# A change to a kernel

A Trainium2 kernel in raw Bass. Each change is traced through the code before it is run; then its result is given, and at the end why.

## The inputs

From the reference program:

~~~python
D_MODEL = 1024
BATCH = 1
SEQ = 256
DEPTH = 1
DEC_BATCH = 8
DEC_SEQ = 1
PAST_LEN = 2048
PAGE_SIZE = 128
HG_HEADS = 8
HG_KEY = 128
HG_VAL = D_MODEL // HG_HEADS
HG_KW = HG_HEADS * HG_KEY
HG_VW = HG_HEADS * HG_VAL
HG_CHUNK = 32
POOL_WINDOWS = (2, 4, 8, 16)
POOL_GROUPS = 4
POOL_W = D_MODEL
POOL_GW = POOL_W // POOL_GROUPS
POOL_BUF = 15
N_EXPERTS = 32
TOP_K = 4
D_FF = D_MODEL
SWIGLU_LIMIT = 7.0
SWIGLU_ALPHA = 1.702
MOE_BLOCK = 128
PLE_DIM = 256
EPS = 1e-6
IN_COLS = 2 * HG_KW + 2 * HG_VW + POOL_W + 2 * D_MODEL
kernel_name = "hgrn2_pool_gated_moe_ple_step"
_drawn_inputs = setup_inputs
def setup_inputs(seed: int = 0) -> dict:
    key = jax.random.key(seed)
    ks = iter(jax.random.split(key, 32))
    def nrm(shape, scale):
        return scale * jax.random.normal(next(ks), shape, jnp.float32)
    def gain(shape):
        return 1.0 + nrm(shape, 0.05)
    return {
        "x_prompt": nrm((BATCH, SEQ, D_MODEL), 1.0),
        "x_sample": nrm((DEC_BATCH, DEC_SEQ, D_MODEL), 1.0),
        "p_prompt": nrm((DEPTH, BATCH, SEQ, PLE_DIM), 1.0),
        "p_sample": nrm((DEPTH, DEC_BATCH, DEC_SEQ, PLE_DIM), 1.0),
        "state_hgrn": nrm((DEPTH, DEC_BATCH, HG_HEADS, HG_KEY, HG_VAL), 0.5),
        "state_pool": nrm((DEPTH, DEC_BATCH, POOL_BUF, POOL_W), 1.0),
        "g_mix": gain((DEPTH, D_MODEL)),
        "w_in": nrm((DEPTH, D_MODEL, IN_COLS), D_MODEL ** -0.5),
        "hg_lb_logits": nrm((DEPTH + 1, HG_KW), 0.1),
        "hg_norm": gain((DEPTH, HG_VAL)),
        "w_pool": nrm((DEPTH, POOL_GROUPS, POOL_GW, POOL_GW), POOL_GW ** -0.5),
        "pool_scale": gain((DEPTH, POOL_W)),
        "w_out": nrm((DEPTH, D_MODEL, D_MODEL), D_MODEL ** -0.5),
        "g_ffn": gain((DEPTH, D_MODEL)),
        "w_router": nrm((DEPTH, D_MODEL, N_EXPERTS), D_MODEL ** -0.5),
        "b_router": nrm((DEPTH, N_EXPERTS), 0.01),
        "w_gate": nrm((DEPTH, N_EXPERTS, D_MODEL, D_FF), D_MODEL ** -0.5),
        "b_gate": nrm((DEPTH, N_EXPERTS, D_FF), 0.01),
        "w_up": nrm((DEPTH, N_EXPERTS, D_MODEL, D_FF), D_MODEL ** -0.5),
        "b_up": nrm((DEPTH, N_EXPERTS, D_FF), 0.01),
        "w_down": nrm((DEPTH, N_EXPERTS, D_FF, D_MODEL), D_FF ** -0.5),
        "b_down": nrm((DEPTH, N_EXPERTS, D_MODEL), 0.01),
        "g_ple": gain((DEPTH, D_MODEL)),
        "w_ple_gate": nrm((DEPTH, D_MODEL, D_MODEL), D_MODEL ** -0.5),
        "w_ple_proj": nrm((DEPTH, PLE_DIM, D_MODEL), PLE_DIM ** -0.5),
        "g_final": gain((D_MODEL,)),
    }
def setup_inputs(seed=0):
    import zlib
    import numpy as np
    out = dict(_drawn_inputs(seed))
    spreads = {}
    factors = {'b_gate': 8.0, 'b_up': 8.0, 'b_down': 8.0, 'g_ple': 7.31}
    for name, (base, spread) in spreads.items():
        noise = np.random.default_rng([zlib.crc32(name.encode()), seed]).standard_normal(out[name].shape)
        drawn = base * np.exp(spread * noise) if base else spread * noise
        out[name] = __import__('jax').numpy.asarray(drawn.astype(out[name].dtype))
    for name, factor in factors.items():
        out[name] = (out[name] * factor).astype(out[name].dtype)
    return out
~~~

## The kernel

This version passes the check below. Parts that the changes do not touch are left out, as marked.

~~~python
from contextlib import ExitStack
import numpy as np
import concourse.bass as bass
from concourse import mybir
F32 = mybir.dt.float32
I32 = mybir.dt.int32
U32 = mybir.dt.uint32
ALU = mybir.AluOpType
ACT = mybir.ActivationFunctionType
AX_X = mybir.AxisListType.X
P = 128
D = 1024
SEQ = 256
NS = 8
T = SEQ + NS
TS = (P, P, NS)
NT = len(TS)
ORD = (2, 0, 1)
KD = D // P
# ... lines 20 to 24 left out
NE = 32
TOPK = 4
CAP = 64
NBLK = -(-T // CAP)
NTAB = NBLK * NE + 2
# ... lines 30 to 33 left out
HALF = 512
PLE = 256
GRAN = 2048
NGRAN = 3 * D * D // (P * GRAN)
RING = 16
PAIRS = NE // 2
PER = 2
# ... lines 41 to 93 left out
def build(nc, x_prompt, x_sample, p_prompt, p_sample, state_hgrn, state_pool, g_mix, w_in,
# ... lines 95 to 100 left out
    drain_count, before = {}, {}
    seen, last = {"a": 0, "v": 0}, {}
    for name, bank, e in jobs:
        seen[e] += 1
        drain_count[name] = seen[e]
        before[name] = last.get(bank)
        last[bank] = name
    with ExitStack() as ctx:
        def sem(name):
            return ctx.enter_context(nc.semaphore(name))
        arena = ctx.enter_context(nc.sbuf_tensor("arena", [P, 53208], F32))
        bank = [ctx.enter_context(nc.psum_tensor(f"bank{n}", [P, HALF], F32)) for n in range(8)]
        at = [0]
        def take(floats):
            at[0] += floats
            assert at[0] <= 53208, at[0]
            return at[0] - floats
        def view(start, floats, rows=P):
            return arena[0:rows, start:start + floats]
        R = take(NGRAN * GRAN)
        X = take(3 * D)
        HT = take(KD * T)
# ... lines 123 to 128 stand in the diff
        ident = view(take(P), P)
        MASKS = take(P)
# ... lines 131 to 137 stand in the diff
        wr = view(take(KD * NE), KD * NE).rearrange("p (k e) -> p k e", k=KD)
        LB = take(8)
# ... lines 140 to 155 stand in the diff
        eps = view(take(1), 1)
        flag = view(take(1), 1, 1).bitcast(I32)
# ... lines 158 to 163 left out
        def rows3(start):
            return view(start, 3 * D).rearrange("p (t d) -> p t d", t=3)
# ... lines 166 to 168 left out
        hT = heads(HT)
# ... lines 170 to 191 left out
        mT = heads(HG + 8256)
        htok = rows3(V)
# ... lines 194 to 207 stand in the diff
        xT_e = view(G12, D)
# ... lines 209 to 215 stand in the diff
        oh = view(HT + 6 * NTAB + 3 * P, 3 * P).rearrange("p (t c) -> p t c", t=3)
        esel = view(HT + 6 * NTAB + 6 * P, P)
        eis = view(HT + 6 * NTAB + 7 * P, NTAB)
        iota = view(take(P), P)
# ... lines 220 to 224 left out
        lg, msk, wdn = (small(NE) for _ in range(3))
# ... lines 226 to 228 left out
        ssum, rsum = small(1), small(1)
# ... lines 230 to 237 stand in the diff
        xT = heads(V + HALF)
        pgs = rows3(HG)
        yout = rows3(HG + 3072)
        sq = view(TMP, D)
        filled = sem("bank_filled")
# ... lines 243 to 251 left out
        ld = {n: sem(f"{n}_loaded") for n in names}
        s_rows = sem("normalised_rows_ready")
# ... lines 254 to 276 left out
        s_oh = sem("token_selectors_ready")
        s_ohw = sem("weighted_selectors_ready")
        s_used = sem("granule_used")
        s_gr = [sem(f"granule{g}_loaded") for g in range(RING)]
        s_twin = [sem(f"two_places{g}_loaded") for g in range(RING // 2)]
        s_half = [sem(f"first_half_of_last_piece{n}_loaded") for n in range(2)]
        s_ple = [sem(f"embedding_gate_weights{g}_loaded") for g in range(4)]
        s_yh = sem("first_half_of_last_output_in_psum")
        s_yhs = sem("first_half_of_last_output_in_sbuf")
# ... lines 286 to 288 left out
        s_pooled = sem("pooled_rows_ready")
# ... lines 290 to 302 left out
        s_ys = sem("expert_output_in_sbuf")
# ... lines 304 to 312 stand in the diff
        s_dloop = sem("vector_step_in_expert")
# ... lines 314 to 324 left out
        def fill_done(ins, name):
            ins.then_inc(filled, 1)
        def wait_filled(eng, name):
            eng.wait_ge(filled, order[name] + 1)
        def wait_drained(eng, name):
            eng.wait_ge(drained[drainer[name]], drain_count[name])
        def drain_done(ins, name):
            ins.then_inc(drained[drainer[name]], 1)
        def job_bank(name):
            return bank[jobs[order[name]][1]]
        def lanes(t):
            return slice(0, TS[t])
        def toks(t):
            return slice(t * P, t * P + TS[t])
        def every_fourth(a):
# ... lines 340 to 345 stand in the diff
            return range(2 if t < 2 else 4)
        def cols(t, n):
            return halves(n) if t < 2 else slice(n * 256, (n + 1) * 256)
        def piece(name):
            _, t, n = name
            return job_bank(name)[:, :] if t < 2 else job_bank(name)[32 * n:32 * n + NS, 0:256]
# ... lines 352 to 359 left out
        def turned_bank(name, dst, copy):
            _, t, half = name
            n = TS[t]
            ks_ = slice(4 * half, 4 * half + 4) if t < 2 else slice(0, KD)
# ... lines 364 to 371 stand in the diff
        @block.sync
        def _(sp):
            for t in range(2):
                sp.dma_start(x[:, t, :], x_prompt[0, toks(t), :]).then_inc(s_x[t], 16)
            wi = w_in[0].rearrange("(k p) n -> p k n", p=P)
            for c, (_, col) in enumerate(W_CHUNKS):
                if c >= NSLOT:
                    wait_filled(sp, last_use[c - NSLOT])
                for n in range(4 if c == 0 else 0):
                    ks_ = slice(2 * n, 2 * n + 2)
                    sp.dma_start(w_slot[0][:, ks_], wi[:, ks_, col:col + HALF]).then_inc(s_w0[n], 16)
# ... lines 383 to 389 stand in the diff
            def load_first(at_, used):
                sp.wait_ge(s_used, used)
                if at_ in early:
                    sp.dma_start(early[at_], source(at_, 0)).then_inc(s_early[at_], 16)
                else:
                    sp.dma_start(gran[place_of(at_)], source(at_, 0)).then_inc(s_gr[place_of(at_)], 16)
# ... lines 396 to 400 left out
            def load_experts(i, e, ats=range(2 * NGRAN * PER)):
                for at_ in ats:
                    sp.wait_ge(s_used, 2 * NGRAN * i + at_ + 3)
                    sp.dma_start(gran[at_ % RING], source(at_, e)).then_inc(s_gr[at_ % RING], 16)
            def load_ple(blocks):
# ... lines 406 to 412 stand in the diff
                for n, (dst, src) in enumerate(((y_prompt[0, toks(0), :], yout[:, 0, :]),
# ... lines 414 to 420 left out
                    sp.dma_start(dst, src).then_inc(s_out, 16)
                sp.wait_ge(s_out, 16 * (4 * r + 4))
            wait_filled(sp, ("o", 1, 1))
            sp.dma_start(wpool, w_pool[0].rearrange("g (k p) n -> p g k n", p=P)).then_inc(ld["wpool"], 16)
            sp.wait_ge(s_stst, 16)
# ... lines 426 to 446 stand in the diff
            load_twins(PAIRS - PER, NE - 2 * PER, NGRAN)
            load_experts(PAIRS - PER, NE - 2 * PER, range(2 * NGRAN, 2 * NGRAN * PER - 2))
# ... lines 449 to 464 left out
        def _(pool):
            chain = [0]
            def step(ins):
                chain[0] += 1
                ins.then_inc(s_pool, 1)
                pool.wait_ge(s_pool, chain[0])
# ... lines 471 to 492 left out
            for g, w in enumerate(WINDOWS):
# ... lines 494 to 499 left out
                                        pattern=[[-BUF, 8]], channel_multiplier=1))
# ... lines 501 to 506 stand in the diff
            wait_drained(pool, ("q", H - 1))
# ... lines 508 to 522 left out
            pool.dma_start(bufrows[0:NS * BUF], rows_of).then_inc(ld["bufrows"], 16)
            pool.dma_start(new_hgrn_prompt[0, 0].rearrange("h k v -> k h v"), state[NCH]).then_inc(s_stst, 16)
# ... lines 525 to 533 stand in the diff
                pool.dma_start(bias_gu[rows], (b_gate, b_up)[r // 2][0][:, halves(r % 2)]).then_inc(ld["bias"], 16)
                pool.dma_start(bias_dd[rows], b_down[0][:, halves(r % 2)]).then_inc(ld["bdown"], 16)
# ... lines 536 to 542 left out
            for r in range(4):
                rows = slice(r * NE, (r + 1) * NE)
# ... lines 545 to 550 stand in the diff
                    s = stat[lanes(t), 8 + t:9 + t]
                    step(pool.tensor_scalar(s, s, EPS, None, ALU.add))
                    pool.tensor_tensor(s, s, power[lanes(t)], ALU.pow).then_inc(s_r3, 1)
# ... lines 554 to 568 left out
        def _(pe):
# ... lines 570 to 584 left out
            def turn_rows(tag, src, ready, n_used=0, tiles=range(NT)):
                for t in tiles:
                    pe.wait_ge(*ready(t))
                    for half in range(2 if t < 2 else 1):
# ... lines 589 to 595 stand in the diff
                        wait_drained(pe, (tag, t, half))
# ... lines 597 to 643 left out
            for t, half in ((0, 0), (0, 1), (1, 0), (1, 1), (2, 0)):
                pe.wait_ge(s_rows, t + 1)
# ... lines 646 to 654 stand in the diff
            for h in range(4):
# ... lines 656 to 663 left out
            for kind in ("q", "f"):
                for h in range(4 if kind == "q" else 0, H):
# ... lines 666 to 668 left out
                    for k in range(KD):
                        ins = pe.matmul(job_bank((kind, h))[:, 0:T],
# ... lines 671 to 682 stand in the diff
            fill_done(ins, ("gf",))
# ... lines 684 to 822 left out
            def merge_product(half, ks):
                name = ("x1", 1, half)
                for k in ks:
                    if k == 0:
                        begin(name)
                    ins = pe.matmul(job_bank(name)[:, :], mT[:, k, toks(1)], wout[:, k, halves(half)],
# ... lines 829 to 837 stand in the diff
                name, n = ("xq", t, half), TS[t]
                begin(name)
# ... lines 840 to 846 stand in the diff
                fill_done(ins, name)
# ... lines 848 to 858 left out
            pe.wait_ge(ld["wr"], 16)
# ... lines 860 to 863 left out
# ... lines 864 to 870 stand in the diff
# ... lines 871 to 896 left out
            def turn_weights():
                pe.wait_ge(s_rt, 4)
                begin(("wT",))
                for t in range(NT):
                    for r in range(4):
                        ins = pe.matmul(bank[5][r * NE:(r + 1) * NE, toks(t)], wdn[lanes(t), t, :],
                                        ident[lanes(t), lanes(t)], start=True, stop=True, tile_position=(0, r * NE))
# ... lines 904 to 910 stand in the diff
                    pe.matmul(bank[4 + k % 4][:, toks(t)], x[lanes(t), t, k * P:(k + 1) * P], ident[lanes(t), lanes(t)],
                              start=(t == 0), stop=False, skip_group_check=True)
            def turn_embeddings():
                pe.wait_ge(ld["ptok"], 32)
# ... lines 915 to 921 left out
            def hp(one):
                return slice(CAP * one, CAP * one + CAP)
# ... lines 924 to 930 stand in the diff
            def gather_samples(halves_, banks):
# ... lines 932 to 938 stand in the diff
# ... lines 939 to 952 left out
            def pair(i0, n, opening=False, late=False, biased=False, last=False, project_tiles=False, alone=False, twins=False,
# ... lines 954 to 956 left out
                def granules(m, g, n=n, twins=twins):
                    for one in range(2):
                        at_ = 2 * NGRAN * n + 8 * m + 2 * g + one
                        if twins:
                            at_ = NGRAN * n + 4 * m + g // 2 * 2 + one
                            pe.wait_ge(s_twin[at_ % (RING // 2)], i0 * (16 * 2 * NGRAN // RING) - 48 + 16 * (at_ // (RING // 2) + 1))
                            yield twin[at_ % (RING // 2)][:, 2 * (g % 2):2 * (g % 2) + 2]
                        elif isinstance(i0, int) and i0 == 0 and at_ in early:
                            pe.wait_ge(s_early[at_], 16)
# ... lines 966 to 972 stand in the diff
                            yield gran[at_ % RING]
                        else:
                            once = first_loads[at_ % RING] + last_loads[at_ % RING]
                            pe.wait_ge(s_gr[at_ % RING], (i0 - PAIRS) * (16 * 2 * NGRAN // RING) + 16 * (once + at_ // RING + 1))
# ... lines 977 to 1119 left out
            def finish(r):
# ... lines 1121 to 1161 left out
                gate(1, 0)
# ... lines 1163 to 1170 stand in the diff
            gather_samples((0,), OPENING)
# ... lines 1172 to 1198 left out
        def _(act):
            def copy_out(name, dst, src):
                wait_filled(act, name)
                drain_done(act.activation(dst, src, ACT.Copy), name)
# ... lines 1203 to 1215 left out
            def squares(scratch, count, tiles=range(NT)):
                for t in tiles:
                    if count == 0:
                        act.wait_ge(s_x[t], 16)
                    else:
                        wait_drained(act, ("x1", t, pieces(t)[-1]))
                    s = stat[lanes(t), 4 * count + t:4 * count + t + 1]
# ... lines 1223 to 1231 stand in the diff
            act.wait_ge(s_sqs, 1)
            act.activation(stat[0:NS, 2:3], stat[0:NS, 2:3], ACT.Sqrt, bias=eps[0:NS], scale=1.0 / D)\
               .then_inc(s_sumsq, 1)
# ... lines 1235 to 1244 stand in the diff
                wait_filled(act, name)
                for k in range(4):
                    ins = act.activation(hT[:, k, toks(t)], job_bank(name)[:, k * P:(k + 1) * P], ACT.Copy,
                                         scale=gmix[:, k:k + 1])
                drain_done(ins, name)
# ... lines 1250 to 1272 left out
            def merge_gate_blocks(blocks):
                for c in blocks:
# ... lines 1275 to 1277 left out
                        wait_drained(act, ("gT", c + 5))
# ... lines 1279 to 1284 stand in the diff
            act.dma_start(v_dram, v[0:NS, 2, :]).then_inc(s_vrows, 16)
# ... lines 1286 to 1332 left out
            def pool_gate(blocks):
                for c in blocks:
                    name = ("gbT", c)
                    wait_filled(act, name)
                    drain_done(act.activation(gbT[:, c, :], job_bank(name)[:, 0:T], ACT.Sigmoid), name)
            pool_gate(range(4))
            for half in range(2):
# ... lines 1340 to 1355 stand in the diff
            def rows_in(i, c):
                act.wait_ge(s_xg, 2 * i + c + 1)
                for k in range(4 * c, 4 * c + 4):
                    ins = act.activation(xT_e[:, k * P:(k + 1) * P],
                                         bank[STEADY[k // 2]][:, (k % 2) * P:(k % 2 + 1) * P], ACT.Copy,
                                         scale=gffn_4[:, k:k + 1])
                ins.then_inc(s_xe, 1)
            def projected(t, n):
# ... lines 1364 to 1369 stand in the diff
            def pair(i, first=False, late=False, last=False, project_tiles=False):
# ... lines 1371 to 1373 left out
                act.activation(sig_sb, g_sb, ACT.Sigmoid, scale=ALPHA).then_inc(s_gsig, 1)
# ... lines 1375 to 1385 left out
                if last:
# ... lines 1387 to 1398 stand in the diff
                first = 3 if r else 0
                def sum_x(t):
                    wait_drained(act, ("xr" + r, t, 1))
                    if t != ORD[1]:
                        act.wait_ge(s_sq3, first + (0, 2, 1)[t])
# ... lines 1404 to 1463 left out
        def _(dve):
            chain = [0]
            def step(ins):
                chain[0] += 1
                ins.then_inc(s_dve, 1)
                dve.wait_ge(s_dve, chain[0])
            def copy_out(name, dst, src):
                wait_filled(dve, name)
                drain_done(dve.tensor_copy(dst, src), name)
# ... lines 1473 to 1481 left out
            dve.tensor_reduce(stat[0:NS, 2:3], htok[0:NS, 2, :], AX_X, ALU.add).then_inc(s_sqs, 1)
            for t in range(NT):
                dve.wait_ge(s_sumsq, t + 1)
                s = stat[lanes(t), t:t + 1]
                step(dve.reciprocal(s, s))
# ... lines 1487 to 1494 stand in the diff
            dve.tensor_tensor(l0, l0, m, ALU.subtract)
# ... lines 1496 to 1542 left out
            def merge_gate_blocks(blocks):
                for c in blocks:
                    wait_drained(dve, ("gT", c))
                    wait_drained(dve, ("gaT", c))
# ... lines 1547 to 1557 stand in the diff
            copy_out(("v", 1, 1), v[:, 1, halves(1)], job_bank(("v", 1, 1))[:, :])
# ... lines 1559 to 1660 left out
            for c in range(KD):
# ... lines 1662 to 1667 left out
                dve.tensor_tensor(mT[:, c, :], mT[:, c, :], gbT[:, c, :], ALU.add).then_inc(s_merged, 1)
            def add_to_x(tag, t, parts_=None):
# ... lines 1670 to 1696 stand in the diff
                dve.tensor_tensor(by_expert(ohw), by_expert(oh), weight, ALU.mult).then_inc(s_ohw, 1)
            def select_experts(i):
                mine = eis[:, bass.ds(2 * i, 2)].unsqueeze(2).to_broadcast([P, 2, CAP])
                dve.tensor_copy(esel.rearrange("p (e c) -> p e c", e=2), mine).then_inc(s_esel, 1)
            def turned_x1(t, half):
                name, n = ("xq", t, half), TS[t]
                ks_ = slice(4 * half, 4 * half + 4) if t < 2 else slice(0, KD)
# ... lines 1704 to 1710 stand in the diff
                    ins = dve.max(top[:, t, :], lg[:, t, :])
# ... lines 1712 to 1724 left out
                ins.then_inc(s_rt, 1)
# ... lines 1726 to 1736 stand in the diff
            for c in (0, 32, 64, 96):
                logits(c, 2)
            drain_done(logits(0, 0), ("lg", 0))
# ... lines 1740 to 1756 left out
            def slots_of(b):
                return dve.scalar_tensor_tensor(slot_tab[:, :, b * NE:(b + 1) * NE],
# ... lines 1759 to 1765 stand in the diff
            step(dve.tensor_tensor(exw, exw, rsum.to_broadcast([P, NT, TOPK]), ALU.mult))
            step(dve.tensor_tensor(hit, hit, exw.unsqueeze(3).to_broadcast(one_hot), ALU.mult))
            dve.tensor_reduce(wdn, hit.rearrange("p t k e -> p t e k"), AX_X, ALU.add).then_inc(s_rt, 1)
# ... lines 1769 to 1779 left out
            step(dve.tensor_reduce(stat[0:8, 16:17], bank[4][0:8, 3 * NE:4 * NE], AX_X, ALU.max))
# ... lines 1781 to 1788 stand in the diff
                dve.wait_ge(s_xg, 2 * i + 2)
# ... lines 1790 to 1807 left out
                for c in range(2):
                    dve.wait_ge(s_uclip, 2 * i + c + 1)
                    dve.scalar_tensor_tensor(by_fours(act_sb)[:, c], every_fourth(u_sb)[:, c], 1.0, every_fourth(g_sb)[:, c],
                                             ALU.add, ALU.mult).then_inc(s_actr, 1)
                if not last:
                    select_experts(i + 1)
                for c in range(2):
# ... lines 1815 to 1821 stand in the diff
                        dve.wait_ge(s_mix, 8 * i + k + 1)
# ... lines 1823 to 1837 left out
            def finish(r):
                r1 = 1 if r else 0
                def rows_of_x(t):
# ... lines 1841 to 1847 stand in the diff
                    step(dve.tensor_tensor(o, pps[t][lanes(t), w], o, ALU.mult))
                    dve.tensor_tensor(xo[lanes(t), t, w], xo[lanes(t), t, w], o, ALU.add).then_inc(s_xfin, 1)
                def scale(t, w, c):
# ... lines 1851 to 1904 left out
~~~

## The check

Each version is built for the chip and then run in the instruction-level simulator with its race detector on. The run must end, and the outputs must be finite and agree with the reference within bounds. A version can fail by a data race, a semaphore race, a deadlock, NaN or inf, wrong values, a read of memory that it has not written, or a refusal by the build. The simulator fills memory that was never written with NaN and refuses most reads of bytes that still belong to an earlier tile.

## Change 1, to the kernel above

~~~diff
--- before.py
+++ after.py
@@ -123,6 +123,7 @@
         HG = take(5 * KD * T)
         V = take(3 * D)
         OG = take(3 * D)
+        BAND = take(4 * (144 + P))
         TMP = take(2 * HALF)
         G0 = take(D)
         G12 = take(2 * D)
@@ -131,7 +132,6 @@
         cmask = view(MASKS, P).bitcast(I32)
         before_t = view(take(P), P)
         ones = view(take(P), P)
-        BAND = take(4 * (144 + P))
         DM = take(64)
         dm8 = view(DM, 64).rearrange("p (b c) -> p b c", b=8)
         selw = view(take(32), 32).rearrange("p (g b) -> p g b", g=4)
@@ -140,16 +140,13 @@
         lb = view(LB, 8)
         omlb = view(take(8), 8)
         lgin = view(OG, P)
-        gfin_rows = view(OG + P, 2 * P)
         gain_rows = view(OG + 3 * P, P)
-        gfin_rows_4 = view(OG + 4 * P, 4 * P)
         lbt = view(take(32), 32)
         PS = take(P)
         pscale, hgn = view(PS, KD), view(PS + KD, 1)
         br_b = view(take(NE), NE)
         gple = view(take(KD), KD)
         gmix = view(take(KD), KD)
-        gffn = view(take(KD), KD)
         gffn_4 = view(take(KD), KD)
         power = view(take(1), 1)
         stat = view(take(32), 32)
@@ -194,14 +191,12 @@
         bufrows = view(V, D)
         wpool = view(HG, 2048).rearrange("p (g k n) -> p g k n", g=4, k=2)
         wout = view(R + 8 * GRAN, 8192).rearrange("p (k n) -> p k n", k=KD)
-        h2 = rows3(OG)
         gran = [view(HG + (g - 8) * GRAN if 8 <= g < 12 else R + (g if g < 8 else g - 4) * GRAN, GRAN).rearrange(
             "p (j n) -> p j n", j=2) for g in range(RING)]
         twin = [view(HG + (g - 4) * 2 * GRAN if 4 <= g < 6 else R + (g if g < 4 else g - 2) * 2 * GRAN, 2 * GRAN).rearrange(
             "p (j n) -> p j n", j=4) for g in range(RING // 2)]
-        early = {7: view(TMP, GRAN).rearrange("p (j n) -> p j n", j=2),
-                 17: view(V + D, GRAN).rearrange("p (j n) -> p j n", j=2),
-                 18: view(HG + 8192, GRAN).rearrange("p (j n) -> p j n", j=2)}
+        early = {n: view(start, GRAN).rearrange("p (j n) -> p j n", j=2) for n, start in (
+            (3, OG), (4, OG + GRAN), (5, TMP), (10, V + D), (15, HG + 8192))}
         wproj = view(V + D, 2048).rearrange("p (k n) -> p k n", k=2)
         bias_gu = view(V, HALF)
         bias_dd = view(V + HALF, HALF)
@@ -209,7 +204,7 @@
         y_sb = sig_sb = act_sb = view(G12 + D, D)
         g_sb = actT = view(TMP, D)
         u_sb = view(G0, D)
-        comb = view(BAND, T)
+        comb = view(DM, T)
         slot_tab = view(HT, 3 * NTAB).rearrange("p (t c) -> p t c", t=3)
         wt_tab = view(HT + 3 * NTAB, 3 * NTAB).rearrange("p (t c) -> p t c", t=3)
         ohw = view(HT + 6 * NTAB, 3 * P).rearrange("p (t c) -> p t c", t=3)
@@ -230,8 +225,8 @@
         wT = view(FS, T)
         assert small.at <= D
         ptok = view(BAND + T, 3 * PLE).rearrange("p (t d) -> p t d", t=3)
-        pT = [view(MASKS, T), view(DM, T)]
-        pps = [view(X + t * D, D) for t in range(NT)]
+        pT = [view(MASKS, T), view(BAND, T)]
+        pps = [view(OG + t * D, D) for t in range(NT)]
         xt = heads(HG + 8192)
         gfin_b = view(R + 10240, D)
         xo = rows3(R + 16384)
@@ -304,9 +299,10 @@
         s_mix = sem("combined_slice_in_psum")
         s_mixed = sem("combined_slice_added_to_turned_x")
         s_esel = sem("expert_selector_ready")
-        s_h2s = sem("sample_rows_in_four_row_groups")
+        s_xs = sem("sample_rows_in_four_row_groups")
+        s_regrouped = sem("rows_of_x_regrouped_by_fours")
+        s_sel = sem("tokens_of_experts_found")
         s_rinv = sem("rms_of_last_tile_ready")
-        s_h2l = sem("normalised_rows_of_last_tile_ready")
         s_early = {n: sem(f"early_piece{n}_loaded") for n in early}
         s_end = sem("experts_done")
         s_stst = sem("prompt_state_stored")
@@ -340,6 +336,10 @@
             return a.rearrange("r (g p j) -> r g p j", g=2, j=4)
         def by_fours(a):
             return a.rearrange("r (g j p) -> r g p j", g=2, j=4)
+        def half_by_fours(a):
+            return a.rearrange("r (j p) -> r p j", j=4)
+        def half_every_fourth(a):
+            return a.rearrange("r (p j) -> r p j", j=4)
         def halves(h):
             return slice(h * HALF, (h + 1) * HALF)
         def pieces(t):
@@ -364,8 +364,9 @@
             src = job_bank(name)[:, 0:(ks_.stop - ks_.start) * n].rearrange("p (k t) -> p k t", t=n)
             copy(name, dst[:, ks_, toks(t)], src)
         OPENING, STEADY = (6, 7, 2, 3), (0, 1, 6, 7)
+        FIRST = RING + len(early)
         def place_of(at_):
-            return (at_ + (3 if at_ < 7 else 2)) % RING if at_ <= 16 else at_ % RING
+            return (at_ + 5 - sum(n < at_ for n in early)) % RING if at_ < FIRST else at_ % RING
         first_loads = [sum(place_of(a) == g for a in range(2 * NGRAN * PER) if a not in early) for g in range(RING)]
         last_loads = [sum(a % RING == g for a in range(2 * NGRAN, 2 * NGRAN * PER)) for g in range(RING)]
         block = ctx.enter_context(nc.Block())
@@ -383,7 +384,7 @@
                 if c > 0:
                     sp.dma_start(w_slot[c % NSLOT], wi[:, :, col:col + HALF]).then_inc(s_w[c % NSLOT], 16)
             parts_4 = [w.rearrange("o e (g p j) n -> (o e) g p j n", j=4, p=P) for w in (w_gate, w_up, w_down)]
-            ple = w_ple_gate[0].rearrange("(g j p) n -> g p j n", j=2, p=P)
+            ple_4 = w_ple_gate[0].rearrange("(g p j) n -> g p j n", j=4, p=P)
             def source(at_, e):
                 n, m, g, one = at_ // 24, at_ // 8 % 3, at_ // 2 % 4, at_ % 2
                 return parts_4[m][e + 2 * n + one, g // 2, :, 2 * (g % 2):2 * (g % 2) + 2]
@@ -406,7 +407,7 @@
                 used = NGRAN * NE * blocks + 3
                 for g in range(4):
                     sp.wait_ge(s_used, used + g)
-                    sp.dma_start(gran[g], ple[g]).then_inc(s_ple[g], 16)
+                    sp.dma_start(gran[g], ple_4[g // 2, :, 2 * (g % 2):2 * (g % 2) + 2]).then_inc(s_ple[g], 16)
                 sp.wait_ge(s_used, used + 5)
                 sp.dma_start(gfin_b, g_final.partition_broadcast(P)).then_inc(ld["gfin"], 16)
             def store_y(r):
@@ -426,21 +427,25 @@
             for k in range(4):
                 sp.dma_start(wout[:, 2 * k:2 * k + 2], w_out[0].rearrange("(k p) n -> p k n", p=P)[
                     :, 2 * k:2 * k + 2]).then_inc(ld["wout"], 16)
-            for at_ in (0, 1, 2, 3, 4, 14, 15, 16):
+            for at_ in range(3):
+                load_first(at_, 8)
+            wait_drained(sp, ("oT", 1, 1))
+            for at_ in (3, 4, 16, 17, 18, 19, 20):
                 load_first(at_, 8)
             sp.wait_ge(s_osq, 1)
-            load_first(7, 8)
+            load_first(5, 8)
             sp.wait_ge(s_ust, 32)
-            for at_ in (5, 6, 8, 9):
+            for at_ in (6, 7, 8, 9):
                 load_first(at_, 12)
-            load_first(17, 12)
-            for at_ in range(10, 14):
+            load_first(10, 12)
+            for at_ in range(11, 16):
                 load_first(at_, 18)
-            load_first(18, 18)
-            for at_ in range(19, 2 * NGRAN * PER):
-                load_first(at_, at_ + (0 if at_ < 26 else 1 if at_ < 35 else 3))
+            holder = {place_of(at_): at_ for at_ in range(FIRST) if at_ not in early}
+            for at_ in range(FIRST, 2 * NGRAN * PER):
+                load_first(at_, 19 + holder[place_of(at_)])
+                holder[place_of(at_)] = at_
                 if at_ == 34:
-                    sp.wait_ge(s_used, 36)
+                    sp.wait_ge(s_used, 19 + 10)
                     sp.dma_start(wproj, w_ple_proj[0].rearrange("(k p) n -> p k n", p=P)).then_inc(ld["wproj"], 16)
             with sp.Fori(1, PAIRS // PER - 1) as q:
                 load_twins(PER * q, 2 * PER * q, NGRAN * PER)
@@ -501,6 +506,14 @@
                 step(pool.affine_select(out=m, in_=m, compare_op=ALU.is_ge, fill=0.0, base=BUF - 1,
                                         pattern=[[BUF, 8]], channel_multiplier=-1))
             pool.memset(dm8[:, 0, 0:1], 1.0).then_inc(s_const, 1)
+            wait_filled(pool, ("hT", 2, 0))
+            for t in range(NT):
+                for c in range(2):
+                    ins = pool.tensor_copy(by_fours(v[lanes(t), t, :])[:, c], every_fourth(x[lanes(t), t, :])[:, c])
+                step(ins)
+            for t in range(NT):
+                ins = pool.tensor_copy(x[lanes(t), t, :], v[lanes(t), t, :])
+            ins.then_inc(s_regrouped, 1)
             wait_filled(pool, ("q", 5))
             for b in range(NS):
                 pool.dma_start(s0[:, b], state_hgrn[0, b].rearrange("h k v -> k h v")).then_inc(ld["s0"], 16)
@@ -525,9 +538,6 @@
             wait_drained(pool, ("ur", 1))
             pool.dma_start(new_pool_prompt[0, 0], urows[0:BUF]).then_inc(s_ust, 16)
             pool.dma_start(new_pool_sample[0, :, BUF - 1, :], urows[BUF:BUF + NS]).then_inc(s_ust, 16)
-            pool.wait_ge(s_pooled, 1)
-            pool.dma_start(ptok[:, 0:2, :], p_prompt[0, 0].rearrange("(t p) d -> p t d", p=P)).then_inc(ld["ptok"], 16)
-            pool.dma_start(ptok[0:NS, 2, :], p_sample[0, :, 0, :]).then_inc(ld["ptok"], 16)
             wait_filled(pool, ("ypT", KD - 1))
             for r in range(4):
                 rows = slice(r * NE, (r + 1) * NE)
@@ -545,6 +555,9 @@
                 step(pool.tensor_copy(eis[rows, 0:NBLK * NE].rearrange("p (b e) -> p b e", e=NE),
                                       ident[rows, rows].unsqueeze(1).to_broadcast([NE, NBLK, NE])))
             pool.memset(eis[:, NBLK * NE:NTAB], 0.0).then_inc(s_esel, 1)
+            pool.wait_ge(s_used, 19 + 4)
+            pool.dma_start(ptok[:, 0:2, :], p_prompt[0, 0].rearrange("(t p) d -> p t d", p=P)).then_inc(ld["ptok"], 16)
+            pool.dma_start(ptok[0:NS, 2, :], p_sample[0, :, 0, :]).then_inc(ld["ptok"], 16)
             def finish(r1):
                 for n, t in enumerate((0, 2, 1)):
                     pool.wait_ge(s_sq3, 3 * r1 + n + 1)
@@ -589,7 +602,7 @@
                         n_used = turn_half_rows(tag, src, t, half, n_used)
             def keep_warm(n, out, width=256):
                 for _ in range(n):
-                    pe.matmul(out[:, 0:width], ident, h2[:, 0, 0:width], start=True, stop=True)
+                    pe.matmul(out[:, 0:width], ident, x[:, 0, 0:width], start=True, stop=True)
             def wait_turned(tag, tiles=range(NT)):
                 for t in tiles:
                     for half in range(2 if t < 2 else 1):
@@ -646,9 +659,8 @@
                 turn_half_rows("hT", htok, t, half)
                 if (t, half) == (0, 0):
                     pe.wait_ge(ld["lbin"], 16)
-                    pe.wait_ge(ld["gple"], 16)
                     pe.wait_ge(ld["gmix"], 16)
-                    fill_done(pe.transpose(bank[7][:, 0:32], lgin[0:32, :], ident[0:32, 0:32]), ("lb",))
+                    fill_done(pe.transpose(bank[7][:, 0:24], lgin[0:24, :], ident[0:24, 0:24]), ("lb",))
             for _ in range(3):
                 pe.matmul(bank[6][:, 0:P], ident, ident, start=True, stop=True)
             wait_turned("hT")
@@ -671,12 +683,7 @@
                                         w_slot[c % NSLOT][:, k, (h % 4) * P:(h % 4 + 1) * P], hT[:, k, :],
                                         start=(k == 0), stop=(k == KD - 1))
                     fill_done(ins, (kind, h))
-            pe.wait_ge(ld["gffnr"], 32)
             begin(("gf",))
-            for j in range(2):
-                pe.transpose(bank[5][:, 4 * j:4 * j + 4], gfin_rows[0:4, j:2 * P:2], ident[0:4, 0:4])
-            for j in range(4):
-                pe.transpose(bank[5][:, 32 + 2 * j:34 + 2 * j], gfin_rows_4[0:2, j:4 * P:4], ident[0:2, 0:2])
             pe.wait_ge(ld["pscale"], 16)
             pe.wait_ge(ld["hgn"], 16)
             ins = pe.transpose(bank[5][:, 8:9 + KD], gain_rows[0:KD + 1, :], ident[0:KD + 1, 0:KD + 1])
@@ -829,9 +836,6 @@
                                     start=(k == 0), stop=(k == KD - 1))
                     if k == KD - 1:
                         fill_done(ins, name)
-            def every_other(k):
-                first = 2 * P * (k // 2) + k % 2
-                return slice(first, first + 2 * P - 1, 2)
             def turn_x(t, half, n_used=0):
                 for n in pieces(t)[2 * half:2 * half + 2] if t == 2 else (half,):
                     wait_drained(pe, ("x1", t, n))
@@ -840,7 +844,7 @@
                 for j, k in enumerate(range(4 * half, 4 * half + 4) if t < 2 else range(KD)):
                     if t == 2 and k == 4:
                         wait_drained(pe, ("x1", 2, 3))
-                    ins = pe.transpose(job_bank(name)[:, j * n:(j + 1) * n], x[0:n, t, every_other(k)],
+                    ins = pe.transpose(job_bank(name)[:, j * n:(j + 1) * n], x[0:n, t, k * P:(k + 1) * P],
                                        ident[0:n, 0:n])
                     if j == 0 and n_used:
                         ins.then_inc(s_used, n_used)
@@ -864,7 +868,6 @@
             fill_done(logits(bank[0], 0, range(KD)), ("lg", 0))
             merge_product(1, range(KD))
             turn_x(1, 0, 6)
-            pe.wait_ge(s_rows, 5)
             keep_warm(1, bank[5], P)
             turn_x(1, 1)
             begin(("lg", 1))
@@ -904,7 +907,7 @@
                 fill_done(ins, ("wT",))
             def down_bias(k):
                 rows = slice(k // 4 * NE, (k // 4 + 1) * NE)
-                pe.matmul(bank[4 + k % 4][:, 0:T], bias_dd[rows, (k % 4) * P:(k % 4 + 1) * P], wT[rows, :], start=True,
+                pe.matmul(bank[4 + k % 4][:, 0:T], bias_dd[rows, k % 4:HALF:4], wT[rows, :], start=True,
                           stop=False, skip_group_check=True, tile_position=(rows.start, 0))
             def turn_x1(k):
                 for t in range(NT):
@@ -924,7 +927,7 @@
             def gather(ks, banks, signal=None, n_used=1):
                 for k in ks:
                     for t in range(2):
-                        ins = pe.matmul(bank[banks[k // 2]][:, (k % 2) * P:(k % 2 + 1) * P], h2[:, t, slice(k * P, (k + 1) * P)], oh[:, t, :],
+                        ins = pe.matmul(bank[banks[k // 2]][:, (k % 2) * P:(k % 2 + 1) * P], x[:, t, k * P:(k + 1) * P], oh[:, t, :],
                                         start=(k % 2 == 0 and t == 0), stop=False, skip_group_check=True)
                         if signal and k == 0 and t == 0:
                             ins.then_inc(signal, n_used)
@@ -932,7 +935,7 @@
                 for j in range(2):
                     for r in [r for half in halves_ for r in (2 * half, 2 * half + 1)]:
                         rows = slice(32 * r, 32 * r + NS)
-                        ins = pe.matmul(bank[banks[r]][:, j * P:(j + 1) * P], h2[rows, 2, slice(j * P, (j + 1) * P)], oh[rows, 2, :],
+                        ins = pe.matmul(bank[banks[r]][:, j * P:(j + 1) * P], x[rows, 2, j * P:(j + 1) * P], oh[rows, 2, :],
                                         start=False, stop=True, skip_group_check=True, tile_position=(32 * r, 0))
                         if j == 1 and r % 2 == 1:
                             ins.then_inc(s_xg, 1)
@@ -966,7 +969,7 @@
                             yield early[at_]
                         elif isinstance(i0, int) and i0 == 0:
                             place = place_of(at_)
-                            pe.wait_ge(s_gr[place], 16 if at_ <= 16 else 16 * ((at_ - 19) // RING + 2))
+                            pe.wait_ge(s_gr[place], 16 if at_ < FIRST else 16 * ((at_ - FIRST) // RING + 2))
                             yield gran[place]
                         elif isinstance(i0, int):
                             pe.wait_ge(s_gr[at_ % RING], 16 * (first_loads[at_ % RING] + (at_ - 2 * NGRAN) // RING + 1))
@@ -1163,8 +1166,7 @@
                 gate(1, 1)
                 gate(1, 2)
             pe.wait_ge(s_oh, 1)
-            pe.wait_ge(s_h2s, 1)
-            pe.wait_ge(s_h2l, 1)
+            pe.wait_ge(s_xs, 1)
             for t in range(2):
                 wait_drained(pe, ("xq", 1, t))
             gather(range(4), OPENING)
@@ -1223,9 +1225,10 @@
                     sum_squares(x[lanes(t), t, :], scratch(t)[lanes(t)], s)
                     rms(s, D, s_sumsq)
             act.dma_start(x[0:NS, 2, :], x_sample[:, 0, :]).then_inc(s_x[2], 16)
-            act.dma_start(lgin[24:32, :], g_mix.rearrange("o (k p) -> (o k) p", p=P)).then_inc(ld["gmix"], 16)
+            act.dma_start(lgin[16:24, :], g_mix.rearrange("o (k p) -> (o k) p", p=P)).then_inc(ld["gmix"], 16)
             act.dma_start(lgin[0:16, :], hg_lb_logits.rearrange("d (h k) -> (d h) k", k=P)).then_inc(ld["lbin"], 16)
-            act.dma_start(lgin[16:24, :], g_ple.rearrange("o (k p) -> (o k) p", p=P)).then_inc(ld["gple"], 16)
+            act.dma_start(gple.rearrange("p (g j) -> p g j", j=4),
+                          g_ple[0].rearrange("(g p j) -> p g j", p=P, j=4)).then_inc(ld["gple"], 16)
             act.wait_ge(s_const, 1)
             act.activation(stat[:, 31:32], eps, ACT.Sqrt)
             squares(lambda t: view(TMP, D), 0, range(2))
@@ -1235,10 +1238,10 @@
             act.dma_start(gain_rows[KD:KD + 1], hg_norm).then_inc(ld["hgn"], 16)
             act.dma_start(gain_rows[0:KD], pool_scale.rearrange("o (k p) -> (o k) p", p=P)).then_inc(ld["pscale"], 16)
             act.dma_start(br_b, b_router.partition_broadcast(P)[:, 0, :]).then_inc(ld["br"], 16)
-            act.dma_start(wr.rearrange("p (g j) e -> p g j e", j=2),
-                          w_router[0].rearrange("(g p j) e -> p g j e", p=P, j=2)).then_inc(ld["wr"], 16)
-            act.dma_start(gfin_rows[0:4], g_ffn.rearrange("o (g q) -> (o g) q", g=4)).then_inc(ld["gffnr"], 16)
-            act.dma_start(gfin_rows_4[0:2], g_ffn.rearrange("o (g q) -> (o g) q", g=2)).then_inc(ld["gffnr"], 16)
+            act.dma_start(wr.rearrange("p (g j) e -> p g j e", j=4),
+                          w_router[0].rearrange("(g p j) e -> p g j e", p=P, j=4)).then_inc(ld["wr"], 16)
+            act.dma_start(gffn_4.rearrange("p (g j) -> p g j", j=4),
+                          g_ffn[0].rearrange("(g p j) -> p g j", p=P, j=4)).then_inc(ld["gffnr"], 16)
             wait_drained(act, ("lb",))
             for t in range(2):
                 name = ("hT", t, 0)
@@ -1279,6 +1282,7 @@
                     else:
                         act.wait_ge(s_gaf, c - 2)
                     drain_done(act.activation(sig[(c + KD) % 3], job_bank(name)[:, 0:T], ACT.Sigmoid), name)
+            act.wait_ge(s_regrouped, 1)
             copy_out(("v", 0, 0), v[:, 0, halves(0)], job_bank(("v", 0, 0))[:, :])
             copy_out(("v", 1, 0), v[:, 0, halves(1)], job_bank(("v", 1, 0))[:, :])
             wait_drained(act, ("v", "s", 3))
@@ -1340,16 +1344,11 @@
                 name = ("ur", half)
                 copy_out(name, urows[:, halves(half)], job_bank(name)[0:BUF + NS, :])
             pool_gate(range(4, KD))
-            squares(lambda t: h2[:, t, :], 1, (2, 0))
-            act.wait_ge(s_rows, 4)
+            squares(lambda t: xT_e, 1, (2, 0))
             for r in range(1, 4):
-                ins = act.activation(h2[32 * r:32 * r + NS, 2, 0:256], h2[0:NS, 2, 256 * r:256 * r + 256], ACT.Copy)
-            ins.then_inc(s_h2s, 1)
-            squares(lambda t: h2[:, t, :], 1, (1,))
-            act.wait_ge(s_rinv, 1)
-            for c in range(2):
-                ins = act.activation(by_fours(h2[:, 1, :])[:, c], every_fourth(x[:, 1, :])[:, c], ACT.Copy, scale=stat[:, 5:6])
-            ins.then_inc(s_h2l, 1)
+                ins = act.activation(x[32 * r:32 * r + NS, 2, 0:256], x[0:NS, 2, 256 * r:256 * r + 256], ACT.Copy)
+            ins.then_inc(s_xs, 1)
+            squares(lambda t: xT_e, 1, (1,))
             act.activation(stat[:, 31:32], eps, ACT.Exp)
             act.wait_ge(s_rt, 3)
             act.activation(exw, exw, ACT.Exp).then_inc(s_rta, 1)
@@ -1364,6 +1363,7 @@
                 name = ("pp", t, n)
                 copy_out(name, pps[t][lanes(t), cols(t, n)], piece(name))
             def times_gain(pairs, done):
+                act.wait_ge(ld["gple"], 16)
                 act.wait_ge(s_mixed, 8 * (pairs + 1))
                 for k in range(KD):
                     act.activation(xT[:, k, :], xt[:, k, :], ACT.Copy, scale=gple[:, k:k + 1]).then_inc(done, 1)
@@ -1387,12 +1387,12 @@
                     act.wait_ge(s_cT, i + 1)
                     act.activation(comb, bank[7][:, 0:T], ACT.Copy).then_inc(s_c, 1)
                     act.wait_ge(s_yh, 1)
-                    act.activation(y_sb[:, halves(0)], bank[0][:, :], ACT.Copy).then_inc(s_yhs, 1)
+                    act.activation(half_by_fours(y_sb[:, halves(0)]), half_every_fourth(bank[0][:, :]), ACT.Copy).then_inc(s_yhs, 1)
                 else:
                     rows_in(i + 1, 0)
                     rows_in(i + 1, 1)
                     act.wait_ge(s_y, i + 1)
-                    act.activation(y_sb[:, halves(0)], bank[2][:, :], ACT.Copy).then_inc(s_ys, 1)
+                    act.activation(half_by_fours(y_sb[:, halves(0)]), half_every_fourth(bank[2][:, :]), ACT.Copy).then_inc(s_ys, 1)
                     act.wait_ge(s_cT, i + 1)
                     act.activation(comb, bank[4][:, 0:T], ACT.Copy).then_inc(s_c, 1)
             def finish(r):
@@ -1487,8 +1487,7 @@
                 dve.tensor_scalar(htok[lanes(t), t, :], x[lanes(t), t, :], s, None, ALU.mult).then_inc(s_rows, 1)
             l0, l1, m = lbt[:, 0:8], lbt[:, 8:16], lbt[:, 16:24]
             wait_filled(dve, ("lb",))
-            dve.tensor_copy(gple, bank[7][:, 16:24])
-            dve.tensor_copy(gmix, bank[7][:, 24:32])
+            dve.tensor_copy(gmix, bank[7][:, 16:24])
             drain_done(dve.tensor_copy(lbt[:, 0:16], bank[7][:, 0:16]), ("lb",))
             wait_drained(dve, ("lb",))
             step(dve.tensor_tensor(m, l0, l1, ALU.max))
@@ -1547,11 +1546,8 @@
                     dve.scalar_tensor_tensor(GT[:, c, :], sig[(c + KD) % 3], hgn, GT[:, c, :], ALU.mult, ALU.mult)\
                        .then_inc(s_gaf, 1)
             wait_filled(dve, ("gf",))
-            dve.tensor_copy(view(PS, KD + 1), bank[5][:, 8:9 + KD])
-            wait_filled(dve, ("gf",))
-            dve.tensor_copy(gffn_4.rearrange("p (g j) -> p j g", j=4), bank[5][:, 32:40].rearrange("p (j g) -> p j g", j=4))
-            copy_out(("gf",), gffn.rearrange("p (g j) -> p j g", j=2),
-                     bank[5][:, 0:8].rearrange("p (j g) -> p j g", j=2))
+            copy_out(("gf",), view(PS, KD + 1), bank[5][:, 8:9 + KD])
+            dve.wait_ge(ld["gffnr"], 16)
             copy_out(("v", 0, 1), v[:, 1, halves(0)], job_bank(("v", 0, 1))[:, :])
             for j in range(4):
                 copy_out(("v", "s", j), v[0:NS, 2, cols(2, j)], bank[4][32 * j:32 * j + NS, 0:256])
@@ -1670,27 +1666,33 @@
                 for n in parts_ or pieces(t):
                     name = (tag, t, n)
                     wait_filled(dve, name)
-                    xs = x[lanes(t), t, cols(t, n)]
-                    drain_done(dve.tensor_tensor(xs, piece(name), xs, ALU.add), name)
+                    xs = half_by_fours(x[lanes(t), t, halves(n if t < 2 else n // 2)])
+                    if t == 2:
+                        xs = xs[:, 64 * (n % 2):64 * (n % 2) + 64, :]
+                    drain_done(dve.tensor_tensor(xs, half_every_fourth(piece(name)), xs, ALU.add), name)
             def root(t):
                 dve.wait_ge(s_sumsq, 3 + ORD.index(t) + 1)
-                s = stat[lanes(t), 4 + t:5 + t]
-                return dve.reciprocal(s, s)
+                return dve.reciprocal(rinv[lanes(t), t:t + 1], stat[lanes(t), 4 + t:5 + t])
+            rms, rinv = stat[:, 4:7], stat[:, 24:27]
             for t in (2, 0):
                 add_to_x("x1", t)
-                step(root(t))
-                ins = [dve.tensor_scalar(by_fours(h2[lanes(t), t, :])[:, c], every_fourth(x[lanes(t), t, :])[:, c],
-                                         stat[lanes(t), 4 + t:5 + t], None, ALU.mult) for c in range(2)]
-                ins[1].then_inc(s_rows, 1)
-            for c in (32, 64):
-                dve.tensor_copy(stat[c:c + NS, 6:7], stat[0:NS, 6:7])
-            step(dve.tensor_copy(stat[96:96 + NS, 6:7], stat[0:NS, 6:7]))
+            step(root(2))
+            for c in (32, 64, 96):
+                dve.tensor_copy(rinv[c:c + NS, 2:3], rinv[0:NS, 2:3])
             def by_expert(rows):
                 return rows.rearrange("p t (e c) -> p t e c", e=2)
             slots = iota[:, CAP:2 * CAP].unsqueeze(1).unsqueeze(1).to_broadcast([P, NT, 2, CAP])
             def select_tokens(i):
                 mine = slot_tab[:, :, bass.ds(2 * i, 2)].unsqueeze(3).to_broadcast([P, NT, 2, CAP])
-                dve.tensor_tensor(by_expert(oh), slots, mine, ALU.is_equal).then_inc(s_oh, 1)
+                dve.tensor_tensor(by_expert(oh), slots, mine, ALU.is_equal).then_inc(s_sel, 1)
+                dve.wait_ge(s_sel, i)
+                dve.tensor_tensor(oh, oh, rinv.unsqueeze(2).to_broadcast([P, NT, P]), ALU.mult).then_inc(s_oh, 1)
+            def select_first():
+                for t in range(NT):
+                    for e in range(2):
+                        ins = dve.tensor_scalar(oh[:, t, CAP * e:CAP * e + CAP], iota[:, CAP:2 * CAP],
+                                                slot_tab[:, t, e:e + 1], rinv[:, t:t + 1], ALU.is_equal, ALU.mult)
+                ins.then_inc(s_oh, 1)
             def weigh_tokens(i):
                 weight = wt_tab[:, :, bass.ds(2 * i, 2)].unsqueeze(3).to_broadcast([P, NT, 2, CAP])
                 dve.wait_ge(s_oh, i + 1)
@@ -1704,7 +1706,7 @@
                 k4 = ks_.stop - ks_.start
                 wait_filled(dve, name)
                 drain_done(dve.tensor_tensor(hT[:, ks_, toks(t)], job_bank(name)[:, 0:k4 * n].rearrange(
-                    "p (k t) -> p k t", t=n), gffn[:, ks_].unsqueeze(2).to_broadcast([P, k4, n]), ALU.mult), name)
+                    "p (k t) -> p k t", t=n), gffn_4[:, ks_].unsqueeze(2).to_broadcast([P, k4, n]), ALU.mult), name)
             experts = iota[:, 0:NE].unsqueeze(1).to_broadcast([P, TOPK, NE])
             def choose(tiles):
                 for t in tiles:
@@ -1726,11 +1728,12 @@
             def logits(c, t):
                 rows = slice(c, c + TS[t])
                 return dve.scalar_tensor_tensor(lg[rows, t, :], job_bank(("lg", t % 2))[rows, t * NE:(t + 1) * NE],
-                                                stat[rows, 4 + t:5 + t], br_b[rows], ALU.mult, ALU.add)
+                                                rinv[rows, t:t + 1], br_b[rows], ALU.mult, ALU.add)
             step(dve.memset(lg[:, 2, :], 0.0))
             turned_x1(2, 0)
             turned_x1(0, 0)
             turned_x1(0, 1)
+            step(root(0))
             add_to_x("x1", 1, (0,))
             dve.wait_ge(ld["br"], 16)
             wait_filled(dve, ("lg", 0))
@@ -1759,7 +1762,7 @@
                                                 bank[4][:, 0:NT * NE].rearrange("p (t e) -> p t e", t=NT),
                                                 FAR - CAP * b, msk, ALU.add, ALU.mult)
             step(slots_of(0))
-            select_tokens(0)
+            select_first()
             dve.wait_ge(s_rta, 1)
             step(dve.tensor_reduce(ssum, exw, AX_X, ALU.add))
             step(dve.reciprocal(rsum, ssum))
@@ -1781,8 +1784,9 @@
             drain_done(dve.tensor_scalar(flag, stat[0:1, 16:17], CAP + 0.5, None, ALU.is_gt), ("rank",))
             dve.memset(wt_tab[:, :, NBLK * NE:NTAB], 0.0)
             dve.wait_ge(s_rt, 4)
-            step(dve.tensor_copy(wt_tab[:, :, 0:NBLK * NE].rearrange("p t (b e) -> p t b e", e=NE),
-                                 wdn.unsqueeze(2).to_broadcast([P, NT, NBLK, NE])))
+            step(dve.tensor_tensor(wt_tab[:, :, 0:NBLK * NE].rearrange("p t (b e) -> p t b e", e=NE),
+                                   wdn.unsqueeze(2).to_broadcast([P, NT, NBLK, NE]),
+                                   rms.unsqueeze(2).unsqueeze(3).to_broadcast([P, NT, NBLK, NE]), ALU.mult))
             def pair(i, first=False, last=False):
                 if first:
                     first_rows_in(1)
@@ -1815,7 +1819,7 @@
                     dve.wait_ge(s_aT, 2 * i + c + 1)
                     dve.tensor_copy(actT[:, halves(c)], bank[4 + c][:, :]).then_inc(s_aTs, 1)
                 dve.wait_ge(s_y, i + 1)
-                dve.tensor_copy(y_sb[:, halves(1)], bank[1 if last else 3][:, :]).then_inc(s_ys, 2 if last else 1)
+                dve.tensor_copy(half_by_fours(y_sb[:, halves(1)]), half_every_fourth(bank[1 if last else 3][:, :])).then_inc(s_ys, 2 if last else 1)
                 if last:
                     for k in range(KD):
                         src = bank[(2 + k) % 8][:, 0:T]
@@ -1841,7 +1845,8 @@
                     for half in range(2):
                         name = ("xr" + r, t, half)
                         wait_filled(dve, name)
-                        drain_done(dve.tensor_copy(xo[lanes(t), t, halves(half)], job_bank(name)[lanes(t), :]), name)
+                        drain_done(dve.tensor_copy(half_every_fourth(xo[lanes(t), t, halves(half)]),
+                                                   half_by_fours(job_bank(name)[lanes(t), :])), name)
                 def final(t, w, n):
                     wait_drained(dve, ("pg" + r, t, n))
                     o = pgs[lanes(t), t, w]
~~~

### Trace

1. The diff in order.
- BAND moves to directly behind OG. `gfin_rows`, `gfin_rows_4`, `gffn` and `h2` go. `early` becomes pieces 3, 4, 5, 10, 15 at OG, OG+GRAN, TMP, V+D, HG+8192.
- `comb` moves to DM, `pT[1]` to BAND, `pps` to OG. New semaphores are `s_xs`, `s_regrouped`, `s_sel`; `s_h2s` and `s_h2l` go.
- `FIRST` = 21, with new `place_of` and a `holder` map. The embedding gate weights, router weights and gains use the by-fours layout.
- SP load order and its `s_used` waits change. Pool regroups x through v and loads `ptok` later.
- PE reads x instead of `h2`, transposes 24 rows for "lb", and strides `bias_dd` by 4.
- ACT squares into `xT_e`, copies sample rows inside x, and regroups y. DVE keeps `rms` and writes `rinv` in stat[:, 24:27], scales `oh` by `rinv` and `wt_tab` by `rms`, and regroups y and xo.

2. Space. BAND only moves, and `gffn` frees 8 floats per partition. No growth.

3. Layout of x. Pool writes `by_fours(v)[:, c]` from `every_fourth(x)[:, c]`: feature 512g+4p+j goes to column 512g+128j+p. `add_to_x` adds `half_every_fourth(piece)` into `half_by_fours(x half)`, the same map. For t=2, piece n has 256 columns, so p runs over 64 values, and the slice starts at 64·(n%2): n=3 takes half 1, p=64..127. This closes.

4. Consumers of the layout. `turn_x` reads x[k*P:(k+1)*P] with k=4g+j, whose partition p is feature 512g+4p+j. `wr` uses "(g p j) e -> p g j e", `gffn_4` and `gple` use the same split, and the expert weights have always used `parts_4`. `ple_4[g//2, :, 2*(g%2):...]` gives blocks 2g and 2g+1. `down_bias` uses columns k%4, k%4+4, and so on, which is 4p+j. y is written as `half_by_fours(y_sb)` from `half_every_fourth(bank)`. `finish` maps `half_by_fours(bank)` back to `half_every_fourth(xo)`. All agree.

5. Scaling. Previously `h2` was x/rms. Now oh·`rinv` gathers x/rms, so the expert inputs match. The combine uses `ohw = oh*weight`, and the weight is wdn·rms, so rinv·rms cancels to wdn. `select_first` computes (iota == slot)·rinv, and `select_tokens(i)` computes the comparison and then multiplies. `s_sel` is raised once per i ≥ 1, so `wait_ge(s_sel, i)` is met exactly by that increment. The multiply therefore does not read stale `oh`, which matters because the Trainium skill's Vector page says the DRAIN does not make a same-engine read-after-write safe. This closes.

6. Pool regroup against earlier users. v and `htok` share V. `wait_filled(pool, ("hT", 2, 0))` means PE has read every `htok` row, since the transposes run in the order 0, 0, 1, 1, 2. Those rows came from DVE reads of x, and the ACT squares preceded them. Each t ends with `step`, so all three v tiles are complete before the copies back. Both operands are in SBUF, legal for this engine.

7. Regroup against later v writers. ACT has `act.wait_ge(s_regrouped, 1)` before `("v",0,0)`. DVE's `copy_out(("v", 0, 1), v[:, 1, ...])` has only `ld["gffnr"]` and its fill. Can DVE overwrite v[:, 1] while Pool still copies it to x? A direct edge is absent. An indirect one would run through PE's `begin` of the v jobs, or through Pool's later s0 load, both in lines left out. This stays open.

8. Early pieces. Piece 3 covers OG..OG+2047 and piece 4 covers OG+2048..OG+4095. OG has 3072 floats and BAND 1088, so the end 4096 is inside 4160. SP loads them after `wait_drained(sp, ("oT", 1, 1))`, which covers the OG readers. Piece 4 also overwrites BAND+0..1023; the old `ptok` load into BAND waited for `s_pooled`. Whether the earlier users of BAND are done before the drain of oT(1,1) depends on lines left out. This also stays open.

9. Places. `place_of(0)`=5, 1→6, 2→7, 6→(11-3)=8, 7→9, 8→10, 9→11, 11→12, 12→13, 13→14, 14→15, 16→(21-5)%16=0, 17→1, 18→2, 19→3, 20→4. That is 16 distinct places. Piece 21 goes to place 5 after `s_used` ≥ 19+0, the release of piece 0. Piece 26 goes to place 10, held by 8, and waits for 27. Piece 37 waits for 19+21 = 40, equal to at+3, the steady rule. PE waits for 16·((at-21)//16+2): at 21 that is 32, the second load of place 5. This closes.

10. Late loads. `wproj` covers V+D, held by early 10, and waits for 29 = 19+10. `ptok` covers BAND+264..1031, held by piece 4, and waits for 23 = 19+4. `pT[1]` takes BAND+0..263, disjoint from it. `pps` ends at OG+3071, below BAND. `comb` takes 264 floats at DM: 64 of DM, 32 of `selw`, 168 of `wr`. The last `wr` read is the logits of tile 1, before routing and therefore before any `s_cT`. This closes.

11. Sample rows. ACT copies x[0:8, 2, 256r..] to rows 32r, after its squares of tile 2, which waited for the drains of x1. PE waits for `s_xs` before gathering. Those rows are not read through `lanes(2)`.

12. `rinv` height. `root(2)` writes rows 0..7 and copies go to 32, 64 and 96. `select_first` reads `rinv[:, 2:3]` on all 128 partitions, and `wt_tab` reads `rms` at full height. Who writes rows 8..31? No printed line does; a constant fill of stat would stand in the Pool lines left out. `oh` itself is read only at rows 32r..32r+7 by `gather_samples`, but the read of stat would still count. Open, and it cannot be settled from printed lines.

13. Removed waits. `s_rows` now stops at 3; the printed waits for 4 and 5 are removed together with the increments. `keep_warm` at turn_x(1) reads x[:, 0], already final because tile 0's x1 drains were met. `s_rinv` loses its printed waiter, which harms nothing. ACT's squares now write `xT_e` in G12; its earlier users are left out.

14. Weighing. The arithmetic, layout, place map and release counts all close. The riskiest new accesses are the full-height read of `rinv[:, 2:3]`, piece 4 over BAND, and DVE's v[:, 1] write beside Pool's regroup. Each depends on unprinted lines, and no printed line proves a failure. The closest closing lines are `wait_drained(sp, ("oT", 1, 1))` for the reload of OG and `act.wait_ge(s_regrouped, 1)` for v. The forecast is a pass with considerable doubt.

Verdict before the run: it passes the check (chance of passing: 57 in 100).

### Result

The version failed with a data race.

~~~text
RaceCondition: Single-core race (core 0)
WRITE(arena) without proper synchronization with prior op READ(arena) which is Pool instruction #71, but this WRITE is only synchronized with Pool instructions through #10.
Prior Instruction I-846 :  PL TensorCopy out=[dt.float32@arena_set+25600:[[53208, 128], [1, 1024]]] in=[dt.float32@arena_set+41344:[[53208, 128], [1, 1024]]] 
Current Instruction I-6068 : DVE TensorCopy wait:S[bank_filled]>=25 out=[dt.float32@arena_set+41344:[[53208, 128], [1, 512]]] in=[dt.float32@bank1_set:[[512, 128], [1, 512]]]  update:S[bank_drained_by_vector]++1
~~~

## Trying a fix

Step 7 found this: Pool #71 reads `v[:, 1]` at 41344 into `x` tile 1 at 25600; DVE's `("v", 0, 1)` copy overwrites 512 columns, synchronized only through Pool #10. DVE needs `s_regrouped`; one wait there also precedes its sample and `("v", 1, 1)` writes.

~~~diff
--- before.py
+++ after.py
@@ -1549,4 +1549,5 @@
             copy_out(("gf",), view(PS, KD + 1), bank[5][:, 8:9 + KD])
             dve.wait_ge(ld["gffnr"], 16)
+            dve.wait_ge(s_regrouped, 1)
             copy_out(("v", 0, 1), v[:, 1, halves(0)], job_bank(("v", 0, 1))[:, :])
             for j in range(4):
~~~

The last Pool copy raises `s_regrouped` to 1 after every read of `v`, so the wait orders all three tiles before DVE's writes. ACT already waits for the same count, and no printed Pool wait before the regrouping needs these DVE copies, so a deadlock is unlikely. Piece 4 over `BAND` and the full-height read of `rinv` remain open from steps 8 and 12 and could show next. Chance of passing: 68 in 100.

The patched version passed the check.

The run confirms that the added wait closes the reported race and that no other failure shows in the simulator; the patched version was not run on a chip. The patch cures the fault and keeps the regrouping. It gives up one overlap: DVE's tile-1 write waits for the copy back of tile 2 as well. Step 7 had left this race open rather than found it. The points of steps 8 and 12 do not fail in the check, but why they hold rests on left-out lines.

## Why change 1 failed

The deciding rule comes from the Trainium skill's architecture page: engines run their own instruction streams and are ordered only by semaphores. ACT's wait by itself therefore orders nothing on DVE. Before the change Pool made no such read, so DVE needed no wait for Pool here.

The increment on the last copy is enough, because each Q7 core is FIFO and completion needs all eight. A chip is exposed to the missing wait too: a late Pool copy would put value rows into `x`. How often that would happen was not measured.

The trace in hindsight. Step 7 asked the right question and left open an edge through PE's `begin` or Pool's s0 load; the message shows that no chain orders the copy. Step 7 put both in left-out lines, but the s0 load is printed: it follows the regroup on Pool, and no printed wait ties DVE's v copy to it. DVE's `wait_drained(dve, ("gT", c))` and `("gaT", c)` stand inside `merge_gate_blocks`, whose definition ends directly before the `("gf",)` and v copies, so it is called only after its definition and its waits cannot order the first v copy. A wait given to one of two writers of v was the printed sign. Step 14 then offered ACT's wait as the closing line "for v", though by itself it orders only ACT's writes. Step 10 said that piece 4 holds the place of `ptok`, but piece 4 ends at BAND+1023, so the last eight floats of `ptok` per partition lie beyond it.

Steps 8 and 12 left two more suspicions open: piece 4 over `BAND`, and the rows of `rinv[:, 2:3]` that no printed line writes. Step 12 asked only about rows 8..31; rows 40..63, 72..95 and 104..127 are in the same case. It also did not count `weigh_tokens`, which reads `oh` at full height. The patched version keeps both unchanged and the check accepts them; that does not settle the chip.

To carry over. When a change lends an existing buffer to another engine as scratch, list every engine and DMA that later writes that buffer and find for each its own wait, or a chain of waits, that follows the scratch's last read; one engine's wait does not by itself cover the others.
